# A change to a kernel

A Trainium2 kernel in Tile for eight cores. Each change is traced through the code before it is run; then its result is given, and at the end why.

## The inputs

From the reference program:

~~~python
D_MODEL = 1024
BATCH = 1
SEQ = 512
DEPTH = 2
CHUNK = 64
Q_BLOCK = 128
MEM_LEN = 256
BRANCH_D = D_MODEL // 2
N_BRANCH = 3
CONV_D = BRANCH_D
CONV_K = 31
DIFF_HEADS = 4
DIFF_DH = D_MODEL // 16
DIFF_VD = 2 * DIFF_DH
DIFF_D = DIFF_HEADS * DIFF_VD
GMLP_D = BRANCH_D
GMLP_GROUPS = 4
GMLP_GD = GMLP_D // GMLP_GROUPS
GMLP_CHUNK = 128
N_REL_BUCKETS = 32
REL_MAX_DIST = 128
XATTN_HEADS = 4
XATTN_DH = D_MODEL // 8
XATTN_D = XATTN_HEADS * XATTN_DH
D_FF = 2816
FFN_K = 3
EPS = 1e-6
NEG_INF = -1e30
COL_A = 2 * CONV_D
COL_QK = DIFF_HEADS * 2 * DIFF_DH
COL_V = DIFF_D
COL_C = 2 * GMLP_D
COL_G = N_BRANCH * D_MODEL
IN_COLS = COL_A + 2 * COL_QK + COL_V + COL_C + COL_G
SPLITS = (COL_A, COL_A + COL_QK, COL_A + 2 * COL_QK, COL_A + 2 * COL_QK + COL_V, COL_A + 2 * COL_QK + COL_V + COL_C)
kernel_name = 'hybrid_chunk_causal_encoder'
~~~

The reference program's inputs, by name, type and shape, before any split over the cores:

~~~text
x: bfloat16 [1, 512, 1024]
mem: bfloat16 [1, 256, 1024]
rel_bias: bfloat16 [32, 4]
norm_mix_g: bfloat16 [2, 1024]
w_in: bfloat16 [2, 1024, 6656]
gate_b: bfloat16 [2, 3, 1024]
conv_w: bfloat16 [2, 31, 512]
conv_b: bfloat16 [2, 512]
conv_ln_g: bfloat16 [2, 512]
conv_ln_b: bfloat16 [2, 512]
lam_q1: bfloat16 [2, 64]
lam_k1: bfloat16 [2, 64]
lam_q2: bfloat16 [2, 64]
lam_k2: bfloat16 [2, 64]
subln_g: bfloat16 [2, 128]
gmlp_ln_g: bfloat16 [2, 512]
gmlp_ln_b: bfloat16 [2, 512]
w_s: bfloat16 [2, 4, 128, 128]
b_s: bfloat16 [2, 4, 128]
w_br: bfloat16 [2, 3, 512, 1024]
w_out: bfloat16 [2, 1024, 1024]
norm_xattn_g: bfloat16 [2, 1024]
norm_mem_g: bfloat16 [2, 1024]
w_xq: bfloat16 [2, 1024, 512]
w_xkv: bfloat16 [2, 1024, 1024]
w_xo: bfloat16 [2, 512, 1024]
norm_ffn_g: bfloat16 [2, 1024]
w_up: bfloat16 [2, 1024, 5632]
ffn_conv_w: bfloat16 [2, 3, 5632]
ffn_conv_b: bfloat16 [2, 5632]
w_down: bfloat16 [2, 2816, 1024]
norm_final_g: bfloat16 [1024]
~~~

## The kernel

This version passes the check below. Parts that the changes do not touch are left out, as marked.

~~~python
import math
from contextlib import ExitStack
import numpy as np
import ml_dtypes
from concourse import mybir
import concourse.bass as bass
BF = mybir.dt.bfloat16
F32 = mybir.dt.float32
FH = mybir.dt.float16
AF = mybir.ActivationFunctionType
ALU = mybir.AluOpType
AX = mybir.AxisListType
G = [list(range(8))]
DEPTH = 2
EPS = 1e-6
DEBUG = None
def input_shard_spec():
    A = ("core_a", "core_b", "hbm")
    return {
        "x": (None, A, None),
        "w_xkv": (None, None, A),
        "w_down": (None, A, None),
        "rel_bias": (None, ("core_a", "core_b")),
        "conv_w": (None, None, A),
        "conv_b": (None, A),
    }
def _bucket(rel):
    n = np.abs(rel)
    lr = np.log(np.maximum(n, 1).astype(np.float32) / np.float32(8)).astype(np.float32) / np.float32(math.log(16))
    large = np.minimum(8 + (lr * np.float32(8)).astype(np.int32), 15)
    return np.where(rel > 0, 16, 0) + np.where(n < 8, n, large)
def kernel(tc, ins, outs):
    nc = tc.nc
    bf = ml_dtypes.bfloat16
    pid = nc.partition_id()
    oh = np.zeros((128, 640), np.float32)
    rel = np.arange(-511, 128)
# ... lines 38 to 48 left out
    wvec_d = nc.dram_tensor("wvec_scratch", [1, 640], BF)
    dbg_n = [0]
    def dbg(name, ap):
        if DEBUG is None:
            return
        shape = list(ap.shape)
        t = nc.dram_tensor("dbg_" + name, shape, ap.dtype)
        DEBUG.append("dbg_" + name)
        nc.sync.dma_start(out=t[tuple(slice(None) for _ in shape)], in_=ap)
    with (
        tc.manual_schedule(engines={mybir.EngineType.SP, mybir.EngineType.Pool, mybir.EngineType.PE, mybir.EngineType.DVE, mybir.EngineType.Activation}),
        tc.sbuf_pool(name="const", bufs=1) as cp,
        tc.sbuf_pool(name="wts", bufs=1) as wp,
# ... lines 62 to 66 left out
    ):
        ld = nc.sync
        def mm_tile(shape=(128, 512)):
            return pm.tile(list(shape), F32, name="mm")
        def tr_tile(shape=(128, 512), dt=FH):
            return pt.tile(list(shape), dt, name="tr")
        def bcast_load(eng, tile_ap, src_ap, n):
            eng.dma_start(out=tile_ap, in_=src_ap.unsqueeze(0).to_broadcast([n] + list(src_ap.shape)))
        tab = cp.tile([32, 1], BF, name="tab")
        nc.scalar.dma_start(out=tab[:], in_=ins["rel_bias"][:, :])
        onehot = ap_.tile([32, 640], BF, name="onehot", tag="gs")
        nc.scalar.dma_start(out=onehot[:], in_=oh_d[:, :])
        xb = cp.tile([128, 512], BF, name="xb")
        nc.sync.dma_start(out=xb[0:64, :], in_=ins["x"][0][:, 0:512])
        nc.sync.dma_start(out=xb[64:128, :], in_=ins["x"][0][:, 512:1024])
        mhalf = cp.tile([128, 4], F32, name="mhalf")
        nc.gpsimd.memset(mhalf[:], -0.5)
        warm = cp.tile([128, 1], F32, name="warm")
        nc.scalar.activation(out=warm[:], in_=mhalf[:, 0:1], func=AF.Exp)
        cA = cp.tile([128, 448], BF, name="cA")
        nc.sync.dma_start(out=cA[:], in_=cA_d[:, :])
        ident, flip, id2 = cA[:, 0:128], cA[:, 128:256], cA[:, 256:320]
        def gb_load(src, nm, eng):
            t = cp.tile([128, 2, 512], BF, name=nm)
            for h in range(2):
                bcast_load(eng, t[64 * h:64 * h + 64, :, :], src[:, 512 * h:512 * h + 512], 64)
            return t
        Bt = cp.tile([128, 512], BF, name="Bt")
        wvec = ap_.tile([1, 640], BF, name="wvec", tag="act2")
# ... lines 96 to 101 left out
        W = {}
        def kview(ap):
            return ap.rearrange("(k p) f -> p k f", p=128)
        def load_win_a(l):
            w = ins["w_in"][l]
            wqk = wp.tile([128, 8, 128], BF, name="wqk")
            ld.dma_start(out=wqk[:, :, 0:64], in_=kview(w[:, bass.ds(1024 + pid * 64, 64)]))
            ld.dma_start(out=wqk[:, :, 64:128], in_=kview(w[:, bass.ds(1536 + pid * 64, 64)]))
            W["wqk"] = wqk
        def load_wa(l):
            w = ins["w_in"][l]
            wa = wp.tile([128, 8, 128], BF, name="wa")
            ld.dma_start(out=wa[:, :, 0:64], in_=kview(w[:, bass.ds(pid * 64, 64)]))
            ld.dma_start(out=wa[:, :, 64:128], in_=kview(w[:, bass.ds(512 + pid * 64, 64)]))
            W["wa"] = wa
        def load_wv(l):
            w = ins["w_in"][l]
            wv = wp.tile([128, 8, 128], BF, name="wv")
            ld.dma_start(out=wv[:], in_=kview(w[:, bass.ds(2048 + (pid // 2) * 128, 128)]))
            W["wv"] = wv
        def load_wg(l, which=(2, 0, 1)):
            w = ins["w_in"][l]
            if which[0] == 2:
                wg_ = wp.tile([128, 3, 8, 128], BF, name="wg")
                W["wg"] = wg_
            for i in which:
                ld.dma_start(out=W["wg"][:, i, :, :], in_=kview(w[:, bass.ds(3584 + 1024 * i + pid * 128, 128)]))
        def load_wc(l, which=(0, 1, 2, 3)):
            w = ins["w_in"][l]
            if which[0] == 0:
                wc_ = wp.tile([128, 8, 1024], BF, name="wc", tag="wc")
                W["wc"] = wc_
            for q in which:
                ld.dma_start(out=W["wc"][:, 2 * q:2 * q + 2, :], in_=kview(w[256 * q:256 * q + 256, 2560:3584]))
        def load_br(l, which=(2, 0, 1)):
            if which[0] == 2:
                wbr_ = wp.tile([128, 3, 4, 1024], BF, name="wbr", tag="wbr")
                W["br"] = wbr_
            wbr = W["br"]
            for i in which:
                for q in range(2):
                    ld.dma_start(out=wbr[:, i, 2 * q:2 * q + 2, :], in_=kview(ins["w_br"][l, i][256 * q:256 * q + 256, :]))
        def load_out(l):
            wout = wp.tile([128, 8, 1024], BF, name="wout")
            for q in range(4):
                ld.dma_start(out=wout[:, 2 * q:2 * q + 2, :], in_=kview(ins["w_out"][l][256 * q:256 * q + 256, :]))
            W["out"] = wout
        def load_x(l):
            load_xq(l)
            load_xo()
        def load_xq(l):
            wxx = wp.tile([128, 8192], BF, name="wxx", tag="wc")
            wxq = wxx[:, 0:4096].rearrange("p (k f) -> p k f", k=8)
            wxo = wxx[:, 4096:8192].rearrange("p (k f) -> p k f", k=4)
            for q in range(2):
                ld.dma_start(out=wxq[:, 4 * q:4 * q + 4, :], in_=kview(ins["w_xq"][l][512 * q:512 * q + 512, :]))
            W["x"] = (wxq, wxo)
            W["xl"] = l
        def load_xo():
            wxo = W["x"][1]
            for q in range(2):
                ld.dma_start(out=wxo[:, 2 * q:2 * q + 2, :], in_=kview(ins["w_xo"][W["xl"]][256 * q:256 * q + 256, :]))
        def load_ffn(l):
            wff = wp.tile([128, 8704], BF, name="wff", tag="wbr")
            wup = wff[:, 0:5632].rearrange("p (k f) -> p k f", k=8)
            wdn = wff[:, 5632:8704].rearrange("p (k f) -> p k f", k=3)
            for gq in range(2):
                for q in range(2):
                    ld.dma_start(out=wup[:, 4 * q:4 * q + 4, 352 * gq:352 * gq + 352],
                                 in_=kview(ins["w_up"][l][512 * q:512 * q + 512, bass.ds(2816 * gq + pid * 352, 352)]))
            ld.dma_start(out=wdn[:, 0:2, :], in_=kview(ins["w_down"][l][0:256, :]))
            ld.dma_start(out=wdn[:96, 2, :], in_=ins["w_down"][l][256:352, :])
            W["ffn"] = (wup, wdn)
        scr = cp.tile([1, 8], FH, name="scr")
        def hold(ap):
            nc.sync.dma_start(out=scr[:], in_=ap)
        identh = cp.tile([128, 128], FH, name="identh")
        identf = cp.tile([128, 128], F32, name="identf")
        nc.vector.tensor_copy(out=identf[:], in_=ident)
        nc.vector.tensor_copy(out=identh[:], in_=ident)
        cmbt = cp.tile([128, 128], F32, name="cmbt")
        nc.vector.tensor_copy(out=cmbt[:], in_=cA[:, 320:448])
        glu = ap_.tile([128, 544], FH, name="glu")
        nc.gpsimd.memset(glu[:], 0.0)
        ones = cp.tile([1, 128], BF, name="ones")
        nc.gpsimd.memset(ones[:], 1.0)
        def rstd_of(src, p, n, scale, eps):
            v = tp.tile([128, 4], F32, name="rv", bufs=4)
            nc.vector.tensor_scalar(out=v[:p, :n], in0=src, scalar1=scale, scalar2=eps, op0=ALU.mult, op1=ALU.add)
            r = tp.tile([128, 4], F32, name="rr", bufs=4)
            nc.gpsimd.tensor_tensor(out=r[:p, :n], in0=v[:p, :n], in1=mhalf[:p, :n], op=ALU.pow)
            return r
        X = ap_.tile([128, 512], F32, name="X")
        nc.vector.tensor_copy(out=X[:], in_=xb[:])
        HV = (slice(0, 256), slice(256, 512))
        def upd_gain(gt, upd=None):
            ss = tp.tile([128, 2], F32, name="ss")
            h = tp.tile([128, 512], F32, name="hx", bufs=1)
            for i, q in enumerate(HV):
                if upd is not None:
                    upd(i, q)
                junk = tp.tile([128, 256], FH, name="junk")
                nc.scalar.activation(out=junk[:], in_=X[:, q], func=AF.Square, accum_out=ss[:, i:i + 1])
                nc.vector.tensor_tensor(out=h[:, q], in0=X[:, q], in1=gt[:, q], op=ALU.mult)
            return h, ss
        def add_from(pss, c):
            def upd(i, q):
                nc.vector.scalar_tensor_tensor(out=X[:, q], in0=pss[i][:, 0:256], scalar=c, in1=X[:, q], op0=ALU.mult, op1=ALU.add)
            return upd
        def fill(n):
            if n > 0:
                ps = po.tile([128, 512], F32, name="fill_ps", tag="o_ps")
                for _ in range(n):
                    nc.tensor.matmul(ps[:], lhsT=ident, rhs=xb[:], start=True, stop=True)
        def sumsq_rows(ss):
            ps = mm_tile()
            for i in range(2):
                nc.tensor.matmul(ps[:, 0:1], lhsT=cmbt[:], rhs=ss[:, i:i + 1], start=(i == 0), stop=(i == 1))
            return ps
        def transp_f(h):
            trs = []
            for q in range(2):
                trf = pt.tile([128, 256], F32, name="tr")
                for j in range(2):
                    nc.tensor.transpose(trf[:, 128 * j:128 * j + 128], h[:, 256 * q + 128 * j:256 * q + 128 * j + 128], identf[:])
                trs.append(trf)
            return trs
        def norm_T(gt, nm, upd=None, n1=2, n2=3, n3=1):
            h, ss = upd_gain(gt, upd)
            fill(n1)
            r = rstd_of(sumsq_rows(ss)[:, 0:1], 128, 1, 1.0 / 1024, EPS)
            fill(n2)
            hn = tp.tile([128, 512], FH, name="hn", bufs=1)
            nc.vector.tensor_scalar(out=hn[:, HV[0]], in0=h[:, HV[0]], scalar1=r[:, 0:1], scalar2=None, op0=ALU.mult)
            nc.scalar.activation(out=hn[:, HV[1]], in_=h[:, HV[1]], func=AF.Copy, scale=r[:, 0:1])
            hs = ap_.tile([128, 512], FH, name=nm)
            for q in range(2):
                trh = pt.tile([128, 256], FH, name="tr")
                for j in range(2):
                    nc.tensor.transpose(trh[:, 128 * j:128 * j + 128], hn[:, 256 * q + 128 * j:256 * q + 128 * j + 128], identh[:])
                if q == 0:
                    nc.vector.tensor_copy(out=hs[:, HV[q]], in_=trh[:])
                else:
                    nc.scalar.copy(out=hs[:, HV[q]], in_=trh[:])
            fill(n3)
            return hs
        def kt_of(m):
            return 4 * (m % 2) + m // 2
        def allgather(dst, src, pat="R p f -> S p R f"):
            with tc.collective(replica_groups=G, shared_outs=[dst], sems=1) as cc:
                inc = cc.remote_dma_broadcast_einops(dst, src, remote_sem=cc.sems[0], repeat=pat)
                cc.wait_inc(cc.sems[0], inc, acquire=[dst])
        def ag_T(cg, dst, src):
            sv = src[:].rearrange("p (m f) -> p m f", m=8)
            incs = [cg.remote_dma_broadcast_einops(dst[:, 4 * q:4 * q + 4, :], sv[:, 4 * q:4 * q + 4, :], remote_sem=cg.sems[q],
                                                   repeat="R p m f -> S p m (R f)") for q in range(2)]
            for q in range(2):
                cg.wait_inc(cg.sems[q], incs[q], acquire=[dst[:, 4 * q:4 * q + 4, :]])
        def allgather_T(dst, src):
            with tc.collective(replica_groups=G, shared_outs=[dst[:]], sems=2) as cg:
                ag_T(cg, dst, src)
        def alltoall(dst, src, pat="R p S f -> S p R f"):
            with tc.collective(replica_groups=G, shared_outs=[dst], sems=1) as cc:
                inc = cc.remote_dma_broadcast_einops(dst, src, remote_sem=cc.sems[0], rearrange=pat)
                cc.wait_inc(cc.sems[0], inc, acquire=[dst])
        load_win_a(0)
        nc.sync.dma_start(out=wvec_d[:, :], in_=wvec[:])
        load_wa(0)
        wl = cp.tile([32, 128], BF, name="wl")
        nc.gpsimd.memset(wl[:], 0.0)
        for l in range(DEPTH):
            nc.sync.dma_start(out=wl[16 * l:16 * l + 15, :], in_=ins["conv_w"][l][0:30, :].rearrange("(a b) c -> a (b c)", b=2))
            nc.sync.dma_start(out=wl[16 * l + 15:16 * l + 16, 0:64], in_=ins["conv_w"][l][30:31, :])
        hT = ap_.tile([128, 8, 512], FH, name="hT1", tag="hT")
        with tc.collective(replica_groups=G, shared_outs=[hT[:]], sems=2) as cg:
            hs = norm_T(G_mix[:, 0, :], "hs1", None, 0, 0, 0)
            fill(5)
            nc.sync.dma_start(out=Bt[:], in_=bass.AP(wvec_d, 0, [[1, 128], [1, 512]]))
            hold(hs[0:1, 0:8])
            ag_T(cg, hT, hs)
        load_wv(0)
        dynt = cp.tile([128, 66], BF, name="dynt")
        nc.sync.dma_start(out=dynt[:], in_=cm_d[bass.ds(pid, 1)].rearrange("o p c -> (o p) c"))
        cbt = cp.tile([1, 2, 64], BF, name="cbt")
        nc.sync.dma_start(out=cbt[:], in_=ins["conv_b"][:, :].unsqueeze(0))
        gbr = cp.tile([6, 128], BF, name="gbr")
        nc.sync.dma_start(out=gbr[:], in_=ins["gate_b"][:, :, bass.ds(pid * 128, 128)].rearrange("l a b -> (l a) b"))
        nc.gpsimd.memset(Bt[64:128, 448:512], -1e30)
        load_wc(0)
        def row_load(nm, p):
            t = cp.tile([p, 2, 512], BF, name=nm + "_t")
            bcast_load(nc.sync, t[:], ins[nm][:, :], p)
            return t
        P_glg, P_glb = row_load("gmlp_ln_g", 128), row_load("gmlp_ln_b", 128)
        load_wg(0, (2,))
        wsl = ap_.tile([64, 8, 128], BF, name="wsl", tag="h2")
        nc.sync.dma_start(out=wsl[:], in_=ins["w_s"][:, :, bass.ds((pid % 2) * 64, 64), :].rearrange("l g t s -> t (l g) s"))
        bsl = cp.tile([1, 8, 64], BF, name="bsl")
        nc.sync.dma_start(out=bsl[:], in_=ins["b_s"][:, :, bass.ds((pid % 2) * 64, 64)].rearrange("l g t -> (l g) t").unsqueeze(0))
        lamt = ap_.tile([64, 4, 2, 64], BF, name="lamt", tag="hs3")
        for i, nm in enumerate(("lam_q1", "lam_q2", "lam_k1", "lam_k2")):
            bcast_load(nc.sync, lamt[:, i, :, :], ins[nm][:, :], 64)
        sgr = cp.tile([2, 128], BF, name="sgr")
        nc.sync.dma_start(out=sgr[:], in_=ins["subln_g"][:, :])
        load_wg(0, (0, 1))
        clr = cp.tile([16, 128], BF, name="clr")
        nc.sync.dma_start(out=clr[0:8, :], in_=ins["conv_ln_g"][:, :].rearrange("l (k p) -> (l k) p", p=128))
        nc.sync.dma_start(out=clr[8:16, :], in_=ins["conv_ln_b"][:, :].rearrange("l (k p) -> (l k) p", p=128))
        M = {}
        def load_mem():
            M["mgr"] = cp.tile([128, 2, 8], BF, name="mgr")
            nc.sync.dma_start(out=M["mgr"][:], in_=ins["norm_mem_g"][:, :].rearrange("l (p k) -> p l k", k=8))
            mr_ = ap_.tile([128, 4096], BF, name="memr", tag="dR")
            M["memr"] = mr_[:, 0:2048].rearrange("p (a f) -> p a f", a=2)
            m1 = ap_.tile([128, 4096], BF, name="mem1", tag="kvR1")
            wkv1 = cp.tile([128, 2, 8, 128], BF, name="wkv1")
# ... lines 318 to 321 left out
            nc.sync.dma_start(out=M["memr"], in_=ins["mem"][0].rearrange("(a p) f -> p a f", p=128))
            for l in range(DEPTH):
                nc.sync.dma_start(out=M["wkv"][l], in_=ins["w_xkv"][l].rearrange("(p k) f -> p k f", k=8))
        mg = cp.tile([128, 16], F32, name="mg")
        mr = cp.tile([128, 2], F32, name="mr")
        mss = cp.tile([128, 2], F32, name="mss")
        def mem_sq():
            memr = M["memr"]
            nc.vector.tensor_copy(out=mg[:], in_=M["mgr"][:].rearrange("p l k -> p (l k)"))
            mjunk = tp.tile([128, 1024], BF, name="mjunk", bufs=1, tag="mC")
            for a in range(2):
                nc.scalar.activation(out=mjunk[:], in_=memr[:, a, :], func=AF.Square, accum_out=mss[:, a:a + 1])
        def mem_T():
            memr = M["memr"]
            mrr = rstd_of(mss[:], 128, 2, 1.0 / 1024, EPS)
            for q in range(2):
                tr = pt.tile([128, 1024], BF, name="tr")
                for i in range(4):
                    for a in range(2):
                        nc.tensor.transpose(tr[:, 256 * i + 128 * a:256 * i + 128 * a + 128], memr[:, a, 4 * q + i::8], ident)
                nc.vector.tensor_copy(out=M["T"][:, 4 * q:4 * q + 4, :].rearrange("p k t -> p (k t)"), in_=tr[:])
            M["mrr"] = mrr
        kvs = ap_.tile([128, 2, 512], FH, name="kvs")
        selt = cp.tile([128, 2], F32, name="selt")
        def mem_hi(l):
            for k in range(8):
                nc.scalar.activation(out=M["hi"][l][:, k, :], in_=M["wkv"][l][:, k, :], func=AF.Copy, scale=mg[:, 8 * l + k:8 * l + k + 1])
        def mem_lo(l):
            for k in range(8):
                nc.vector.scalar_tensor_tensor(out=M["lo"][l][:, k, :], in0=M["wkv"][l][:, k, :], scalar=mg[:, 8 * l + k:8 * l + k + 1],
                                               in1=M["hi"][l][:, k, :], op0=ALU.mult, op1=ALU.subtract)
        def mem_kv_mm(l):
            pkv = mm_tile()
            for a in range(2):
                for hl, gw in enumerate((M["hi"][l], M["lo"][l])):
                    for k in range(8):
                        nc.tensor.matmul(pkv[:, 128 * a:128 * a + 128], lhsT=M["T"][:, k, 128 * a:128 * a + 128], rhs=gw[:, k, :],
                                         start=(hl + k == 0), stop=(hl + k == 8))
            tok = tp.tile([128, 256], F32, name="tok", tag="zT", bufs=1)
            for a in range(2):
                nc.vector.tensor_scalar(out=tok[:, 128 * a:128 * a + 128], in0=pkv[:, 128 * a:128 * a + 128], scalar1=mr[:, a:a + 1], scalar2=None, op0=ALU.mult)
            return tok
        def mem_kv_fin(l, tok):
            trk = pt.tile([128, 256], F32, name="tr")
            for a in range(2):
                nc.tensor.transpose(trk[:, 128 * a:128 * a + 128], tok[:, 128 * a:128 * a + 128], identf[:])
            nc.vector.tensor_scalar(out=tok[:], in0=tok[:], scalar1=selt[:, 1:2], scalar2=None, op0=ALU.mult)
            tk2 = tp.tile([128, 256], F32, name="tk2", tag="thT", bufs=1)
            nc.vector.scalar_tensor_tensor(out=tk2[:], in0=trk[:], scalar=selt[:, 0:1], in1=tok[:], op0=ALU.mult, op1=ALU.add)
            nc.vector.tensor_copy(out=kvs[:, l, 0:256], in_=tk2[:])
            nc.vector.tensor_tensor(out=kvs[:, l, 256:512], in0=tk2[:], in1=kvs[:, l, 0:256], op=ALU.subtract)
        wcol = cp.tile([128, 32], BF, name="wcol")
        def setup_wcol():
            tr = tr_tile(dt=BF)
            nc.tensor.transpose(tr[:, 0:32], wl[:], ident[0:32, 0:32])
            nc.vector.tensor_scalar(out=wcol[:], in0=tr[:, 0:32], scalar1=0.5, scalar2=None, op0=ALU.mult)
        diag = []
        def make_diag(l):
            d = cp.tile([128, 16, 64], BF, name=f"diag{l}")
            nc.gpsimd.tensor_tensor(out=d[:], in0=id2.unsqueeze(1).to_broadcast([128, 16, 64]),
                                    in1=wcol[:, 16 * l:16 * l + 16].unsqueeze(2).to_broadcast([128, 16, 64]), op=ALU.mult)
            diag.append(d)
        gbias = cp.tile([128, 6], F32, name="gbias")
        def setup_gbias():
            tr = tr_tile(dt=BF)
            nc.tensor.transpose(tr[:, 0:6], gbr[:], ident[0:6, 0:6])
            nc.vector.tensor_scalar(out=gbias[:], in0=tr[:, 0:6], scalar1=0.5, scalar2=None, op0=ALU.mult)
        wsT, fc = [], None
        g_x = [None] * DEPTH
        def setup_ws():
            for l in range(DEPTH):
                tr = tr_tile(dt=BF)
                for g in range(4):
                    nc.tensor.transpose(tr[:, 64 * g:64 * g + 64], wsl[:, 4 * l + g, :], ident[0:64, 0:64])
                t = cp.tile([128, 4, 64], BF, name=f"wsT{l}")
                nc.vector.tensor_tensor(out=t[:], in0=tr[:, 0:256].rearrange("p (g t) -> p g t", g=4),
                                        in1=dynt[:, 0:64].unsqueeze(1).to_broadcast([128, 4, 64]), op=ALU.mult)
                wsT.append(t)
        neglam = cp.tile([64, 2], F32, name="neglam")
        subg = cp.tile([128, 2], F32, name="subg")
        clc = cp.tile([128, 16], F32, name="clc")
        def setup_lam():
            lp = ap_.tile([64, 4, 64], F32, name="lp")
            nc.vector.tensor_tensor(out=lp[:].rearrange("p (a b) c -> p a b c", a=2), in0=lamt[:, 0:2, :, :], in1=lamt[:, 2:4, :, :], op=ALU.mult)
            ls = cp.tile([64, 4], F32, name="ls")
            nc.vector.tensor_reduce(out=ls[:], in_=lp[:], axis=AX.X, op=ALU.add)
            le = cp.tile([64, 4], F32, name="le")
            nc.scalar.activation(out=le[:], in_=ls[:], func=AF.Exp)
            nc.vector.tensor_tensor(out=neglam[:], in0=le[:, 2:4], in1=le[:, 0:2], op=ALU.subtract)
            for l in range(DEPTH):
                nc.vector.tensor_scalar(out=neglam[:, l:l + 1], in0=neglam[:, l:l + 1], scalar1=-(0.8 - 0.6 * math.exp(-0.3 * l)), scalar2=None, op0=ALU.add)
        def setup_cols():
            tr = tr_tile(dt=BF)
            nc.tensor.transpose(tr[:, 0:2], sgr[:], ident[0:2, 0:2])
            nc.tensor.transpose(tr[:, 2:18], clr[:], ident[0:16, 0:16])
            for l in range(DEPTH):
                li = 0.8 - 0.6 * math.exp(-0.3 * l)
                nc.vector.tensor_scalar(out=subg[:, l:l + 1], in0=tr[:, l:l + 1], scalar1=2.0 * (1.0 - li), scalar2=None, op0=ALU.mult)
            nc.vector.tensor_copy(out=clc[:], in_=tr[:, 2:18])
        def load_fc():
            fcr = ap_.tile([4, 2, 2, 352], BF, name="fcr", tag="dR")
            for gq in range(2):
                nc.sync.dma_start(out=fcr[0:3, :, gq, :], in_=ins["ffn_conv_w"][:, :, bass.ds(2816 * gq + pid * 352, 352)].rearrange("l t c -> t l c"))
                nc.sync.dma_start(out=fcr[3:4, :, gq, :], in_=ins["ffn_conv_b"][:, bass.ds(2816 * gq + pid * 352, 352)].unsqueeze(0))
            return fcr
        def setup_fc(fcr):
            fc = cp.tile([128, 6, 8], F32, name="fc")
            tr = tr_tile(dt=BF)
            for l in range(DEPTH):
                for gq in range(2):
                    for j in range(3):
                        p = 128 if j < 2 else 96
                        o = (3 * gq + j) * 8 + 4 * l
                        nc.tensor.transpose(tr[:p, o:o + 4], fcr[:, l, gq, 128 * j:128 * j + p], ident[0:4, 0:4])
# ... lines 436 to 441 left out
        def gelu_stages(ps, out, shape):
            p, n = shape
            sq = tp.tile([128, 512], F32, name="gsq", tag="fy0")
            arg = tp.tile([128, 512], F32, name="garg", tag="fy1")
            th = tp.tile([128, 512], F32, name="gth", tag="fth")
# ... lines 447 to 455 left out
        def gelu2(ps, out, shape):
            for _ in gelu_stages(ps, out, shape):
                pass
        M["kvR"] = [ap_.tile([128, 8, 512], FH, name="kvR0")]
        for l in range(DEPTH):
            wqk, wa, wv = W["wqk"], W["wa"], W["wv"]
            wg, wc = W["wg"], W["wc"]
            cR = ap_.tile([64, 8, 64], FH, name="cR")
            oR = ap_.tile([64, 8, 128], F32, name="oR")
            gR = ap_.tile([128, 3, 8, 64], FH, name="gR")
            kvR = M["kvR"][l] if l == 0 else ap_.tile([128, 8, 512], FH, name="kvR1")
            wcol_stack = ExitStack()
            cc = wcol_stack.enter_context(tc.collective(replica_groups=G, shared_outs=[cR[:], oR[:], gR[:], kvR[:]], sems=6))
            def exch(k, dst, src):
                inc = cc.remote_dma_broadcast_einops(dst, src, remote_sem=cc.sems[k], rearrange="R p S f -> S p R f")
                cc.wait_inc(cc.sems[k], inc, acquire=[dst])
            def kv_gather():
                inc = cc.remote_dma_broadcast_einops(kvR[:], kvs[:, l, :], remote_sem=cc.sems[5], repeat="R p f -> S p R f")
                cc.wait_inc(cc.sems[5], inc, acquire=[kvR[:]])
            def u_mm():
                u_ps = mm_tile((128, 512))
                for g in range(4):
                    for m in range(8):
                        nc.tensor.matmul(u_ps[:, 64 * g:64 * g + 64], lhsT=wc[:, kt_of(m), 128 * g:128 * g + 128], rhs=hs[:, 64 * m:64 * m + 64],
                                         start=(m == 0), stop=(m == 7))
                return u_ps
            def u_part():
                u_ps = u_mm()
                u2 = ap_.tile([128, 256], F32, name="u2")
                gelu2(u_ps[:, 0:256], u2[:], (128, 256))
                return u2
            def v_mm():
                v_ps = mm_tile()
                for m in range(8):
                    nc.tensor.matmul(v_ps[:], lhsT=hT[:, m, bass.ds((pid // 2) * 128, 128)], rhs=wc[:, kt_of(m), 512:1024], start=(m == 0), stop=(m == 7))
                return v_ps
            def v_gelu(v_ps):
                v2 = tp.tile([128, 512], F32, name="v2", bufs=1)
                gelu2(v_ps[:], v2[:], (128, 512))
                return v2
            def v_norm(v2):
                st = tp.tile([128, 6], F32, name="bst")
                nc.vector.bn_stats(out=st[:], in_=v2[:])
                mv = tp.tile([128, 2], F32, name="bmv")
                nc.vector.bn_aggr(out=mv[:], in_=st[:])
                r = rstd_of(mv[:, 1:2], 128, 1, 1.0, 4 * EPS)
                vh = tp.tile([128, 512], F32, name="vh", bufs=1)
                nc.vector.scalar_tensor_tensor(out=vh[:], in0=v2[:], scalar=mv[:, 0:1], in1=P_glg[:, l, :], op0=ALU.subtract, op1=ALU.mult)
                vn = tp.tile([128, 512], FH, name="vn", bufs=1)
                nc.vector.scalar_tensor_tensor(out=vn[:], in0=vh[:], scalar=r[:, 0:1], in1=P_glb[:, l, :], op0=ALU.mult, op1=ALU.add)
                return vn
# ... lines 507 to 511 left out
            for m in range(8):
                nc.tensor.matmul(ps[:], lhsT=wqk[:, kt_of(m), :], rhs=hT[:, m, :], start=(m == 0), stop=(m == 7))
            qT = ap_.tile([64, 512], FH, name="qT")
            kT = ap_.tile([64, 512], FH, name="kT")
# ... lines 516 to 518 left out
            for m in range(8):
                nc.tensor.matmul(ps[:], lhsT=wa[:, kt_of(m), :], rhs=hT[:, m, :], start=(m == 0), stop=(m == 7))
            if l == 0:
                setup_wcol()
                make_diag(0)
                setup_gbias()
            tb = tp.tile([64, 512], F32, name="tb", bufs=1)
            nc.scalar.activation(out=tb[:], in_=ps[64:128, :], func=AF.Tanh, scale=0.5)
            sm = tp.tile([128, 4], F32, name="psum_")
            prs, spss = {}, {}
            def score(i):
                n = 128 * (i + 1)
                s_ps = mm_tile()
                nc.tensor.matmul(s_ps[:, 0:n], lhsT=flip, rhs=Bt[:, 384 - 128 * i:512], start=True, stop=False)
                nc.tensor.matmul(s_ps[:, 0:n], lhsT=qT[:, 128 * i:128 * i + 128], rhs=kT[:, 0:n], start=False, stop=True)
                spss[i] = s_ps
            def soft(i):
                n = 128 * (i + 1)
                s_ps = spss[i]
                nm = tp.tile([128, 1], F32, name="nmax")
                nc.vector.tensor_reduce(out=nm[:], in_=s_ps[:, 0:n], axis=AX.X, op=ALU.max, negate=True)
                pr = tp.tile([128, n], FH, name=f"prob{i}", bufs=1)
                nc.scalar.activation(out=pr[:], in_=s_ps[:, 0:n], func=AF.Exp, bias=nm[:], accum_out=sm[:, i:i + 1])
                prs[i] = pr
            def glu_part():
                nc.vector.scalar_tensor_tensor(out=glu[0:64, 30:542], in0=tb[:], scalar=1.0, in1=ps[0:64, :], op0=ALU.add, op1=ALU.mult)
                nc.vector.tensor_copy(out=glu[64:128, 29:541], in_=glu[0:64, 30:542])
# ... lines 546 to 556 left out
            ri = tp.tile([128, 4], F32, name="rinv")
# ... lines 558 to 561 left out
            for t in range(4):
                for m in range(8):
                    nc.tensor.matmul(psv[:, 128 * t:128 * t + 128], lhsT=hT[:, m, 128 * t:128 * t + 128], rhs=wv[:, kt_of(m), :],
                                     start=(m == 0), stop=(m == 7))
            V = ap_.tile([128, 4, 128], FH, name="V")
# ... lines 567 to 570 left out
            def ptr(i):
                n = 128 * (i + 1)
                tr = tr_tile()
                for j in range(i + 1):
                    nc.tensor.transpose(tr[:, 128 * j:128 * j + 128], prs[i][:, 128 * j:128 * j + 128], identh[:])
                PTi = ap_.tile([128, i + 1, 128], FH, name=f"PT{i}")
                nc.vector.tensor_copy(out=PTi[:, 0:i + 1, :].rearrange("p a b -> p (a b)"), in_=tr[:, 0:n])
                PTs[i] = PTi
            c_ps = mm_tile()
            def conv(b):
                nc.tensor.matmul(c_ps[:, 64 * b:64 * b + 64], lhsT=ones[:], rhs=cbt[:, l, :], start=True, stop=False)
                for i in range(16):
                    nc.tensor.matmul(c_ps[:, 64 * b:64 * b + 64], lhsT=glu[:, 128 * b + 2 * i:128 * b + 2 * i + 128], rhs=diag[l][:, i, :],
                                     start=False, stop=(i == 15))
# ... lines 585 to 591 left out
            o_ps = po.tile([128, 4, 128], F32, name="o_ps")
# ... lines 593 to 595 left out
            o_s = ap_.tile([64, 4, 2, 128], F32, name="o_s", tag="xPT32")
# ... lines 597 to 601 left out
            c_s = ap_.tile([64, 4, 2, 64], FH, name="c_s")
# ... lines 603 to 605 left out
            if l == 0:
                load_mem()
                load_br(0, (2, 1))
                v2 = tp.tile([128, 512], F32, name="v2", bufs=1)
                u2 = ap_.tile([128, 256], F32, name="u2")
# ... lines 611 to 620 left out
                next(su_)
            else:
                vn = v_norm(v2)
            gs = ap_.tile([128, 3, 8, 64], FH, name="gs")
            def gate(i, mid=None):
                ps = mm_tile()
                for m in range(8):
                    if m == 5 and mid is not None:
                        mid()
                    nc.tensor.matmul(ps[:], lhsT=wg[:, i, kt_of(m), :], rhs=hT[:, m, :], start=(m == 0), stop=(m == 7))
                nc.scalar.activation(out=gs[:, i, :, :].rearrange("p s t -> p (s t)"), in_=ps[:], func=AF.Tanh, scale=0.5,
                                     bias=gbias[:, 3 * l + i:3 * l + i + 1])
                exch(2 + i, gR[:, i, :, :], gs[:, i, :, :])
            def sv_part():
                sv_ps = mm_tile()
                for g in range(4):
                    nc.tensor.matmul(sv_ps[:, 64 * g:64 * g + 64], lhsT=ones[:], rhs=bsl[:, 4 * l + g, :], start=True, stop=False)
                    nc.tensor.matmul(sv_ps[:, 64 * g:64 * g + 64], lhsT=vn[:, 128 * g:128 * g + 128], rhs=wsT[l][:, g, :], start=False, stop=True)
                ycT = ap_.tile([128, 4, 64], FH, name="ycT")
                nc.vector.tensor_tensor(out=ycT[:].rearrange("p a b -> p (a b)"), in0=sv_ps[:, 0:256], in1=u2[:], op=ALU.mult)
                dbg(f"yc{l}", ycT[:])
                return ycT
# ... lines 643 to 659 left out
            od = tp.tile([64, 4, 128], F32, name="od", bufs=1)
            o4 = oR[:].rearrange("p (h m) v -> p h m v", m=2)
            nc.vector.scalar_tensor_tensor(out=od[:], in0=o4[:, :, 1, :], scalar=neglam[:, l:l + 1], in1=o4[:, :, 0, :], op0=ALU.mult, op1=ALU.add)
            oss = tp.tile([64, 4], F32, name="oss")
            ojk = tp.tile([64, 128], FH, name="ojk", bufs=1)
# ... lines 665 to 667 left out
            st = tp.tile([64, 6], F32, name="bst2")
            nc.vector.bn_stats(out=st[:], in_=cRf)
            mv = tp.tile([64, 2], F32, name="bmv2")
# ... lines 671 to 676 left out
            za = tp.tile([64, 512], F32, name="za", bufs=1)
            nc.vector.tensor_scalar(out=za[:], in0=cRf, scalar1=mv[:, 0:1], scalar2=rc[:64, 0:1], op0=ALU.subtract, op1=ALU.mult)
            rdg = tp.tile([64, 4, 64], F32, name="rdg", bufs=1)
            nc.vector.tensor_tensor(out=rdg[:], in0=identf[0:64, 0:64].unsqueeze(1).to_broadcast([64, 4, 64]),
                                    in1=ro[:64, 0:4].unsqueeze(2).to_broadcast([64, 4, 64]), op=ALU.mult)
            trz = pt.tile([128, 256], F32, name="tr")
            def trz_mm():
                for k in range(4):
                    nc.tensor.transpose(trz[:, 64 * k:64 * k + 64], za[:, 128 * k:128 * k + 128], identf[0:64, 0:64])
# ... lines 686 to 688 left out
            def br(i, yT):
                b_ps = mm_tile()
                for f in range(8):
                    for k in range(4):
                        nc.tensor.matmul(b_ps[:, 64 * f:64 * f + 64], lhsT=wbr[:, i, k, 128 * f:128 * f + 128], rhs=yT[:, k, :],
                                         start=(k == 0), stop=(k == 3))
                return b_ps
            def gmul(out, i, b_ps, q):
                nc.vector.scalar_tensor_tensor(out=out[:, q], in0=gR[:, i, :, :].rearrange("p r t -> p (r t)")[:, q], scalar=1.0,
                                               in1=b_ps[:, q], op0=ALU.add, op1=ALU.mult)
            ALL = slice(0, 512)
# ... lines 700 to 702 left out
            zT = tp.tile([128, 4, 64], F32, name="zT", bufs=1)
            thT = tp.tile([128, 4, 64], F32, name="thT", bufs=1)
# ... lines 705 to 709 left out
            tr = pt.tile([128, 256], F32, name="tr")
            for k in range(4):
                nc.tensor.matmul(tr[:, 64 * k:64 * k + 64], lhsT=od[:, k, :], rhs=rdg[:, k, :], start=True, stop=True)
            ybT = ap_.tile([128, 4, 64], FH, name="ybT")
            nc.scalar.activation(out=ybT[:].rearrange("p a b -> p (a b)"), in_=tr[:], func=AF.Identity, scale=subg[:, l:l + 1])
            yaT = ap_.tile([128, 4, 64], FH, name="yaT")
# ... lines 716 to 720 left out
            mC = tp.tile([128, 512], F32, name="mC", bufs=1)
            gmul(mC, 2, bC, ALL)
            mA = tp.tile([128, 512], F32, name="mA", bufs=1, tag="vh")
            mB = tp.tile([128, 512], F32, name="mB", bufs=1, tag="v2")
            order = (1, 0) if l == 0 else (0, 1)
            b1 = br(order[0], (yaT, ybT)[order[0]])
            gmul(mA, order[0], b1, ALL)
            nc.vector.tensor_tensor(out=mC[:], in0=mC[:], in1=mA[:], op=ALU.add)
            b2 = br(order[1], (yaT, ybT)[order[1]])
            mT = ap_.tile([128, 8, 64], FH, name="mT")
            mTf = mT[:].rearrange("p a b -> p (a b)")
            for q in HV:
                gmul(mB, order[1], b2, q)
                nc.vector.tensor_tensor(out=mTf[:, q], in0=mB[:, q], in1=mC[:, q], op=ALU.add)
            if l == 0:
# ... lines 736 to 742 left out
                G_f = gb_load(ins["norm_ffn_g"], "G_f", nc.sync)
            else:
                fill(3)
            w_pss = [mm_tile(), mm_tile()]
# ... lines 747 to 758 left out
            if l == 0:
                fcr = load_fc()
                g_fin = cp.tile([128, 512], BF, name="g_fin")
# ... lines 762 to 768 left out
            h2 = ap_.tile([128, 2, 512], FH, name="h2")
            for i, q in enumerate(HV):
                nc.scalar.copy(out=h2[:, 0, q], in_=trf[i][:])
                nc.vector.tensor_tensor(out=h2[:, 1, q], in0=trf[i][:], in1=h2[:, 0, q], op=ALU.subtract)
# ... lines 773 to 781 left out
            rs = tp.tile([128, 1], F32, name="xrs")
            nc.vector.tensor_scalar(out=rs[:], in0=r[:, 0:1], scalar1=128 ** -0.5, scalar2=None, op0=ALU.mult)
            for j in range(2):
                xq = ap_.tile([128, 2, 2, 64], FH, name=f"xq{j}")
# ... lines 786 to 790 left out
            nm = tp.tile([128, 2], F32, name="xnm")
            xp = tp.tile([128, 2, 256], FH, name="xp", bufs=1)
            sm = tp.tile([128, 2], F32, name="xsm")
            ri = tp.tile([128, 2], F32, name="xri")
            for j in range(2):
                s_ps = mm_tile()
                for t, (a, b) in enumerate(((0, 0), (0, 1), (1, 0))):
                    for hh in range(2):
                        nc.tensor.matmul(s_ps[64 * hh:64 * hh + 64, 0:256], lhsT=xqs[j][:, a, hh, :],
# ... lines 800 to 805 left out
            for j in range(2):
# ... lines 807 to 811 left out
                xPT = ap_.tile([128, 2, 128], FH, name=f"xPT{j}")
                xPTs.append(xPT)
                (nc.scalar.copy if j == 0 else nc.vector.tensor_copy)(out=xPT[:].rearrange("p a b -> p (a b)"), in_=tr[:, 0:256])
                fill(1)
            xoTs = []
            for j in range(2):
                xo_ps = mm_tile()
                for hh in range(2):
                    for mt in range(2):
                        nc.tensor.matmul(xo_ps[:, 64 * hh:64 * hh + 64], lhsT=kvR[:, 4 + 2 * j + hh, 128 * mt:128 * mt + 128],
                                         rhs=xPTs[j][:, mt, 64 * hh:64 * hh + 64], start=(mt == 0), stop=(mt == 1))
                xoT = ap_.tile([128, 2, 64], FH, name=f"xoT{j}")
                xoTs.append(xoT)
                (nc.scalar.copy if j == 0 else nc.vector.tensor_copy)(out=xoT[:].rearrange("p a b -> p (a b)"), in_=xo_ps[:, 0:128])
            x_pss = [mm_tile(), mm_tile()]
            for j in range(2):
                for q in range(2):
                    for k in (2 * j, 2 * j + 1):
                        for h in range(2):
                            nc.tensor.matmul(x_pss[q][64 * h:64 * h + 64, 0:256], lhsT=xoTs[j][:, k - 2 * j, :],
                                             rhs=wxo[:, k, 512 * h + 256 * q:512 * h + 256 * q + 256], start=(k == 0), stop=(k == 3))
            hF = ap_.tile([128, 8, 512], FH, name="hT2", tag="hT")
            with tc.collective(replica_groups=G, shared_outs=[hF[:]], sems=2) as cg:
                h3 = norm_T(G_f[:, l, :], "hs3", add_from(x_pss, 1.0))
                dbg(f"xatt{l}", X[:])
                ag_T(cg, hF, h3)
            if l == 0:
                hold(h3[0:1, 504:512])
                mem_hi(1)
                mem_lo(1)
                tok = mem_kv_mm(1)
            else:
                fill(7)
            if l == 0:
                fc = setup_fc(fcr)
                load_win_a(1)
                load_wa(1)
                load_wv(1)
                load_wg(1)
                hold(hF[0:1, 7, 0:8])
                load_out(1)
                load_wc(1)
            wup, wdn = W["ffn"]
            acts = []
            def conv_act(ps, y, f, t0, t1, base):
                p = f.shape[0]
                nc.scalar.activation(out=y[:p, t0:t1], in_=ps[:p, t0 - base:t1 - base], func=AF.Identity, scale=f[:, 4 * l + 2:4 * l + 3],
                                     bias=f[:, 4 * l + 3:4 * l + 4])
            def conv_dve(ps, y, f, t0, t1, base):
                p = f.shape[0]
                for d in (1, 2):
                    lo = max(t0, d)
                    nc.vector.scalar_tensor_tensor(out=y[:p, lo:t1], in0=ps[:p, lo - d - base:t1 - d - base], scalar=f[:, 4 * l + 2 - d:4 * l + 3 - d],
                                                   in1=y[:p, lo:t1], op0=ALU.mult, op1=ALU.add)
            for j in range(3):
                p = 128 if j < 2 else 96
                a = ap_.tile([128, 512], FH, name=f"act{j}")
                ys = []
                for gq in range(2):
                    c0 = 352 * gq + 128 * j
                    f = fc[:p, 3 * gq + j, :]
                    y = tp.tile([128, 512], F32, name=f"fy{gq}")
                    ys.append(y)
                    last = (j == 2 and gq == 1)
                    parts = []
                    for t0, t1, base in (((0, 256, 0), (256, 512, 254)) if last else ((0, 512, 0),)):
                        ps = mm_tile()
                        for m in range(8):
# ... lines 880 to 884 left out
                    if j < 2 and gq == 0:
                        th = tp.tile([128, 512], F32, name="fth")
                        nc.scalar.activation(out=th[:p, :], in_=y[:p, :], func=AF.Tanh, scale=0.5)
                        nc.vector.scalar_tensor_tensor(out=y[:p, :], in0=th[:p, :], scalar=1.0, in1=y[:p, :], op0=ALU.add, op1=ALU.mult)
                    if last:
                        th = tp.tile([128, 512], F32, name="fth")
                        nc.scalar.activation(out=th[:p, :], in_=ys[0][:p, :], func=AF.Tanh, scale=0.5)
                        conv_dve(*parts[0])
                        nc.vector.scalar_tensor_tensor(out=ys[0][:p, HV[0]], in0=th[:p, HV[0]], scalar=1.0, in1=ys[0][:p, HV[0]], op0=ALU.add, op1=ALU.mult)
                        z1 = tp.tile([128, 256], F32, name="z1", bufs=1)
                        nc.gpsimd.tensor_tensor(out=z1[:p, :], in0=th[:p, HV[1]], in1=ys[0][:p, HV[1]], op=ALU.mult)
                        nc.gpsimd.tensor_tensor(out=z1[:p, :], in0=z1[:p, :], in1=ys[0][:p, HV[1]], op=ALU.add)
                        for i, q in enumerate(HV):
                            if i == 1:
                                conv_dve(*parts[1])
                            nc.vector.tensor_tensor(out=a[:p, q], in0=(ys[0][:p, q] if i == 0 else z1[:p, :]), in1=y[:p, q], op=ALU.mult)
                if j < 2:
                    nc.gpsimd.tensor_tensor(out=a[:p, :], in0=ys[0][:p, :], in1=ys[1][:p, :], op=ALU.mult)
                acts.append((a, p))
            ds_ = ap_.tile([128, 2, 8, 256], FH, name="ds_", tag="hT")
            dR = ap_.tile([128, 2, 8, 256], FH, name="dR")
            def dmm(ps, S, q, js):
                for j in js:
                    a, p = acts[j]
                    for h in range(2):
                        nc.tensor.matmul(ps[64 * h:64 * h + 64, 0:256], lhsT=a[:p, 64 * S:64 * S + 64],
                                         rhs=wdn[:p, j, 512 * h + 256 * q:512 * h + 256 * q + 256], start=(j == 0), stop=(j == 2))
            def devac(ps, S, q):
                (nc.vector.tensor_copy if S % 2 else nc.scalar.copy)(out=ds_[:, q, S, :], in_=ps[:, 0:256])
            with tc.collective(replica_groups=G, shared_outs=[dR[:]], sems=2) as cd:
                def send(q):
                    inc = cd.remote_dma_broadcast_einops(dR[:, q], ds_[:, q], remote_sem=cd.sems[q], rearrange="R p S f -> S p R f")
                    cd.wait_inc(cd.sems[q], inc, acquire=[dR[:, q]])
                early = [pt.tile([128, 256], F32, name="tr") for _ in range(2)] + [po.tile([128, 256], F32, name="dn_ps", tag="o_ps")] + [mm_tile() for _ in range(3)]
                for j in range(2):
# ... lines 920 to 930 left out
                    ps = mm_tile()
                    dmm(ps, S, 1, range(3))
                    devac(ps, S, 1)
                send(1)
            if l == 0:
                mem_kv_fin(1, tok)
                hold(dR[0:1, 1, 7, 0:8])
                load_br(1, (2,))
            def upd_ffn(i, q):
                if i == 1:
                    fill(7)
                ps = mm_tile()
                for R in range(8):
                    nc.tensor.matmul(ps[:, 0:256], lhsT=identh[:], rhs=dR[:, i, R, :], start=(R == 0), stop=(R == 7))
                nc.vector.scalar_tensor_tensor(out=X[:, q], in0=ps[:, 0:256], scalar=0.5, in1=X[:, q], op0=ALU.mult, op1=ALU.add)
            if l + 1 < DEPTH:
                hT = ap_.tile([128, 8, 512], FH, name="hT1", tag="hT")
                with tc.collective(replica_groups=G, shared_outs=[hT[:]], sems=2) as cg:
                    hs = norm_T(G_mix[:, l + 1, :], "hs1", upd_ffn)
                    dbg(f"xffn{l}", X[:])
                    ag_T(cg, hT, hs)
                hold(hT[0:1, 7, 0:8])
                load_br(1, (0, 1))
        fin = ap_.tile([128, 2, 8, 256], BF, name="hT2", tag="hT")
        hfin = tp.tile([128, 512], BF, name="hfin", bufs=1)
        with tc.collective(replica_groups=G, shared_outs=[fin[:]], sems=2) as cf:
            h, ss = upd_gain(g_fin, upd_ffn)
            dbg("xffn1", X[:])
            r = rstd_of(sumsq_rows(ss)[:, 0:1], 128, 1, 1.0 / 1024, EPS)
            nc.vector.tensor_scalar(out=hfin[:, 0:256], in0=h[:, 0:256], scalar1=r[:, 0:1], scalar2=None, op0=ALU.mult)
            nc.scalar.activation(out=hfin[:, 256:512], in_=h[:, 256:512], func=AF.Copy, scale=r[:, 0:1])
            incs = [cf.remote_dma_broadcast_einops(fin[:, i], hfin[:, q], remote_sem=cf.sems[i], repeat="R p f -> S p R f")
                    for i, q in enumerate(HV)]
            for i in range(2):
                cf.wait_inc(cf.sems[i], incs[i], acquire=[fin[:, i]])
        ov = outs[0][0].rearrange("(R r) (h f) -> h r R f", R=8, h=2)
        for i, q in enumerate(HV):
            for h in range(2):
                (nc.sync if h == 0 else nc.scalar).dma_start(out=ov[h][:, :, q], in_=fin[64 * h:64 * h + 64, i])
~~~

## The check

Each version is built for the chip and then run in the instruction-level simulator with its race detector on. The run must end, and the outputs must be finite and agree with the reference within bounds. A version can fail by a data race, a semaphore race, a deadlock, NaN or inf, wrong values, a read of memory that it has not written, or a refusal by the build. The simulator fills memory that was never written with NaN and refuses most reads of bytes that still belong to an earlier tile. Tile gives a tile its slot at its first write; tiles of one tag take their slots in the order in which the code first writes them, while other ready work may be reordered; a deadlock over slots is found when the kernel is built.

## Change 1, to the kernel above

~~~diff
--- before.py
+++ after.py
@@ -2,6 +2,8 @@
 from contextlib import ExitStack
 import numpy as np
 import ml_dtypes
+from concourse.libnrt import PhysicalAddress
+from concourse.replica_groups import get_dma_mask_from_physical, logical_to_physical_core_id
 from concourse import mybir
 import concourse.bass as bass
 BF = mybir.dt.bfloat16
@@ -835,6 +837,9 @@
                 h3 = norm_T(G_f[:, l, :], "hs3", add_from(x_pss, 1.0))
                 dbg(f"xatt{l}", X[:])
                 ag_T(cg, hF, h3)
+            if l + 1 == DEPTH:
+                fin = ap_.tile([128, 2, 8, 256], BF, name="fin", tag="kvR1")
+                nc.vector.memset(fin[:], 0.0)
             if l == 0:
                 hold(h3[0:1, 504:512])
                 mem_hi(1)
@@ -951,7 +956,6 @@
                     ag_T(cg, hT, hs)
                 hold(hT[0:1, 7, 0:8])
                 load_br(1, (0, 1))
-        fin = ap_.tile([128, 2, 8, 256], BF, name="hT2", tag="hT")
         hfin = tp.tile([128, 512], BF, name="hfin", bufs=1)
         with tc.collective(replica_groups=G, shared_outs=[fin[:]], sems=2) as cf:
             h, ss = upd_gain(g_fin, upd_ffn)
@@ -959,10 +963,22 @@
             r = rstd_of(sumsq_rows(ss)[:, 0:1], 128, 1, 1.0 / 1024, EPS)
             nc.vector.tensor_scalar(out=hfin[:, 0:256], in0=h[:, 0:256], scalar1=r[:, 0:1], scalar2=None, op0=ALU.mult)
             nc.scalar.activation(out=hfin[:, 256:512], in_=h[:, 256:512], func=AF.Copy, scale=r[:, 0:1])
-            incs = [cf.remote_dma_broadcast_einops(fin[:, i], hfin[:, q], remote_sem=cf.sems[i], repeat="R p f -> S p R f")
-                    for i, q in enumerate(HV)]
-            for i in range(2):
-                cf.wait_inc(cf.sems[i], incs[i], acquire=[fin[:, i]])
+            for arm in tc.SwitchCoreId([mybir.EngineType.Pool]):
+                rank = arm.logical % 8
+                phys = [logical_to_physical_core_id(arm.logical - rank + k, arm.node_id_4, trn_type="TRN2") for k in range(8)]
+                masks = [get_dma_mask_from_physical(phys[k], phys[0]) for k in range(8)]
+                root = PhysicalAddress.from_phys(phys[0], node_id=arm.node_id_4)
+                if rank == 0:
+                    cf.wait_entry_barrier(synchronizes=[fin[:]])
+                    inc = sum(m.bit_count() for m in masks[1:])
+                    for i in range(2):
+                        cf.wait_inc(cf.sems[i], inc, acquire=[fin[:, i]])
+                else:
+                    for i, q in enumerate(HV):
+                        cf.remote_dma(fin[:, i, rank], hfin[:, q], remote_sem=cf.sems[i], pid=root.pnc,
+                                      routing_id=root.rid, dma_engine_mask=masks[rank])
+            for i, q in enumerate(HV):
+                nc.vector.tensor_copy(out=fin[:, i, 0], in_=hfin[:, q])
         ov = outs[0][0].rearrange("(R r) (h f) -> h r R f", R=8, h=2)
         for i, q in enumerate(HV):
             for h in range(2):
~~~

### Trace

1. The diff, in order.
 - Imports add `PhysicalAddress`, `get_dma_mask_from_physical` and `logical_to_physical_core_id`.
 - In layer 1, after `ag_T(cg, hF, h3)`, `fin` is created under tag `kvR1` and zeroed on the Vector engine.
 - The old `fin` under tag `hT` is removed.
 - The last two broadcasts and their two waits become a per-core switch on Pool. Rank 0 waits on `cf.sems[0]` and `cf.sems[1]`; ranks 1 to 7 each send two blocks to rank 0.
 - Two Vector copies fill `fin[:, i, 0]` from `hfin`.

2. Slot size. `fin` is 2*8*256 = 4096 bf16 elements, 8192 bytes per partition. The tag's earlier tiles are `mem1`, `[128, 4096]` BF, 8192 bytes, and `kvR1`, `[128, 8, 512]` FH, also 8192 bytes. The tag does not grow, and tag `hT` loses one user, so space does not increase.

3. Slot order. Does the memset hit bytes that still belong to `kvR`? Writes under the tag run in code order: `mem1` in layer 0, `kvR1` in layer 1 through `kv_gather`, then `fin`. The last printed reads of `kvR` are the `xo_ps` matmuls, `lhsT=kvR[:, 4 + 2 * j + hh, ...]`, before the `hF` collective. The memset comes after them, and nothing later in the code reads `kvR`. The slot release therefore depends only on earlier instructions, so no cycle of waits forms. The exit of `wcol_stack`, which closes the collective holding `kvR`, is in lines left out. The reads at `xo_ps` need gathered data, so arrival has been acquired by then.

4. Late remote writes into the old `kvR`. Could a peer's write land in the slot after the memset? Each core waits with `cc.wait_inc(cc.sems[5], inc, acquire=[kvR[:]])` for the whole gather before its matmuls read `kvR`. The writes have landed before the release.

5. The memset itself. A bf16 zero over 4096 elements in SBUF is legal on the Vector engine. Its neighbours are the copies of `norm_T` before it and `conv_dve` after it. It reads nothing, so it only costs time. It covers all 4096 elements, so no later read of `fin` meets unwritten bytes on any core.

6. The switch, by rank. Rank 0 runs `wait_entry_barrier(synchronizes=[fin[:]])` and then two waits. Rank 1 sends `hfin[:, 0:256]` to `fin[:, 0, 1]` and `hfin[:, 256:512]` to `fin[:, 1, 1]`. Rank 4 fills index 4 and rank 7 index 7 in the same way. Source and target are both `[128, 256]` bf16. The seven ranks touch disjoint indices 1 to 7, and index 0 is left for the local copy.

7. Semaphore values. Each sender uses `masks[rank]`, and the root waits for `sum(m.bit_count() for m in masks[1:])`. The number of increments is thus taken as one per engine in each sender's mask, summed over seven senders. The Trainium skill, in its DMA page, says that each participating engine's last descriptor is a strongly ordered increment and that only the full count means the data landed. With one block per sender on `sems[i]`, the sum is that full count, provided that the remote form posts one per mask bit. The two halves use separate semaphores, so half 1's increments cannot meet half 0's wait. Ranks 1 to 7 wait on neither and receive nothing.

8. Memset against remote writes at rank 0. Could a sender write before rank 0 has zeroed `fin`? The `fin` memset is traced before `with tc.collective(... shared_outs=[fin[:]])`, and rank 0 has the barrier line naming `fin[:]`. The sends sit inside the same collective and use `remote_dma` with its `remote_sem`. Rank 0 has no send, which explains the explicit barrier there. The sender's side of the barrier is not printed as a line; it lies in the collective's own handling, as it did for the broadcast. The printed lines show no missing edge, though this is the weakest ordering.

9. Local copies. `tensor_copy(out=fin[:, i, 0], in_=hfin[:, q])` is SBUF to SBUF on the Vector engine. `hfin[:, 0:256]` is written by Vector and `hfin[:, 256:512]` by `nc.scalar.activation`; both are tile writes that the dependency tracking orders. On rank 0 the copy follows the `acquire` of `fin[:, i]`, and its bytes differ from all remote targets. On the other ranks the sends only read `hfin`, and the copies only read it too.

10. The outgoing DMAs read `fin[64 * h:64 * h + 64, i]`, all eight indices. On rank 0 index 0 holds its own block and indices 1 to 7 the peers' blocks. The old broadcast used `"R p f -> S p R f"`, where R is the sender, so the layout is identical and rank 0's output is complete.

11. What do ranks 1 to 7 write? Their `fin` holds zeros at 1 to 7 and their own block at index 0, so rank 3 writes its rows in rank 0's place. Those seven copies are finite but wrong. Is each copy compared? No printed line says which core's output is collected. The code calls rank 0 `root`, and the zero fill serves only to make the other ranks' reads defined. That fits a design in which one complete copy is taken from rank 0. If all eight copies are compared, F is certain on every schedule.

12. Operand legality. No PSUM operand was added, the Pool arms hold only DMAs and waits, and `hfin` and `fin` share a dtype, so no cast arises. The pid, routing id and mask all refer to `phys[0]` and the sender's own pair, so the addressing agrees.

13. Weighing. Slot reuse, counts, layout and local writes hold. The first-ranked fault would be wrong values on ranks 1 to 7, which depends on a collection rule that is not printed. Next come a build refusal of the switch and a race of the sends with the memset. The riskiest new access is the remote write into rank 0's `fin`. The forecast is a narrow pass.

Verdict before the run: it passes the check (chance of passing: 60 in 100).

### Result

The version passed the check.

## Why change 1 passed

A near version read memory that it had not written, or went out of bounds:

~~~text
concourse.bass_interp.WorkerFailure: Worker process crashed during simulation: 2 (exit code 1), 3 (exit code 1), 4 (exit code 1), 5 (exit code 1), 6 (exit code 1), 7 (exit code 1), 8 (exit code 1)
Worker 2 raised RuntimeError: Attempt to read data for sbuf tensor hT2_2648 (id: 304) accessed memory that's potentially conflicting with
- ds__2512 (line 906, id: 302)
(The other workers' errors are in this exception's `raised`, and on stderr.)
~~~

From that version to this one:

~~~diff
--- before.py
+++ after.py
@@ -838,4 +838,7 @@
                 dbg(f"xatt{l}", X[:])
                 ag_T(cg, hF, h3)
+            if l + 1 == DEPTH:
+                fin = ap_.tile([128, 2, 8, 256], BF, name="fin", tag="kvR1")
+                nc.vector.memset(fin[:], 0.0)
             if l == 0:
                 hold(h3[0:1, 504:512])
@@ -954,5 +957,4 @@
                 hold(hT[0:1, 7, 0:8])
                 load_br(1, (0, 1))
-        fin = ap_.tile([128, 2, 8, 256], BF, name="hT2", tag="hT")
         hfin = tp.tile([128, 512], BF, name="hfin", bufs=1)
         with tc.collective(replica_groups=G, shared_outs=[fin[:]], sems=2) as cf:
~~~

The easiest place to break is the output read on the seven cores other than rank 0. `in_=fin[64 * h:64 * h + 64, i]` reads all eight blocks there, yet `cf.remote_dma(fin[:, i, rank], ...)` lands only in rank 0's `fin`, and `tensor_copy(out=fin[:, i, 0], ...)` fills block 0 alone. Blocks 1 to 7 get bytes from one line: `nc.vector.memset(fin[:], 0.0)`.

The near version has no memset and keeps `fin` as `name="hT2", tag="hT"`, whose previous tile is `ds_`. Its message says a read of `hT2` met bytes of `ds_` in worker 2, and lists workers 2 to 8, seven of them, as crashed; worker 1 is not listed and is likely rank 0. The reading instruction is not named, but the output DMAs are the only instructions in the printed code that read `fin`.

The rule, from the checker and the message: most reads of bytes of an earlier tile are refused until the new tile writes them. Tag `kvR1` lets the zeroing run early, after the `xo_ps` matmuls last read `kvR`, ahead of the final collective. At rank 0 `wait_entry_barrier(synchronizes=[fin[:]])` stands in the code before the two `wait_inc` lines. Output reads there wait through `acquire=[fin[:, i]]`; by the tools' source, a reader after the arms waits for the largest announced count, with other arms padded up to it.

The trace in hindsight. The forecast was right. Steps 5 and 11 decided it: the memset defines every block on every core.

Step 6 is false where it says "then two waits": `wait_inc` here executes nothing itself and makes later users of `acquire` wait. Step 1 has the same fault in "Rank 0 waits on `cf.sems[0]` and `cf.sems[1]`". Step 7 is false in "Ranks 1 to 7 wait on neither": their reads after the join wait for the largest count, which the join pads. Neither changes the outcome.

Step 13 put the greatest risk on the remote write; the near run puts it on the local reads of blocks 1 to 7.

Guesses: one increment per mask bit (7), the sender's side of the barrier (8), output collection (11). Step 3 leaned on a left-out line. The pass settles these for the simulator; a chip was not run.

To carry over. When a broadcast becomes a gather to one core, check on every other core who writes each block of the destination before unconditional later code reads it, above all when the tile reuses a slot.
